# A change to a kernel

A Trainium2 kernel in Tile. Each change is traced through the code before it is run; then its result is given, and at the end why.

## The inputs

From the reference program:

~~~python
D_MODEL = 1024
BATCH = 1
SEQ = 1024
DEPTH = 1
CHUNK = 64
Q_BLOCK = 128
POOL_WIDTH = D_MODEL // 2
POOL_WINDOWS = (2, 4, 8, 16)
N_POOL_GROUPS = len(POOL_WINDOWS)
POOL_GROUP = POOL_WIDTH // N_POOL_GROUPS
SB_HEAD_DIM = 64
SB_HEADS = (D_MODEL // 2) // SB_HEAD_DIM
SB_WIDTH = SB_HEADS * SB_HEAD_DIM
IN_WIDTH = POOL_WIDTH + 3 * SB_WIDTH
N_BRANCHES = 2
D_FF = 4 * D_MODEL
RMS_EPS = 1e-6
kernel_name = "hybrid_pool_stickbreak_block"
_drawn_inputs = setup_inputs
def setup_inputs(seed: int = 0) -> dict:
    key = jax.random.key(seed)
    ks = jax.random.split(key, 20)
    f32 = jnp.float32
    nrm = lambda k, shape, fan_in: jax.random.normal(k, shape, f32) * (fan_in ** -0.5)
    gain = lambda k, n: 1.0 + 0.02 * jax.random.normal(k, (n,), f32)
    return {
        "x": jax.random.normal(ks[0], (BATCH, SEQ, D_MODEL), f32),
        "g_pre_mix": gain(ks[1], D_MODEL),
        "w_in": nrm(ks[2], (D_MODEL, IN_WIDTH), D_MODEL),
        "w_pool_mix": nrm(ks[3], (N_POOL_GROUPS, POOL_GROUP, POOL_GROUP), POOL_GROUP),
        "pool_scale": gain(ks[4], POOL_WIDTH),
        "w_br_pool": nrm(ks[5], (POOL_WIDTH, D_MODEL), POOL_WIDTH),
        "w_br_sb": nrm(ks[6], (SB_WIDTH, D_MODEL), SB_WIDTH),
        "w_gate": nrm(ks[7], (D_MODEL, N_BRANCHES * D_MODEL), D_MODEL),
        "b_gate": 0.01 * jax.random.normal(ks[8], (N_BRANCHES * D_MODEL,), f32),
        "w_out": nrm(ks[9], (D_MODEL, D_MODEL), D_MODEL),
        "g_post_mix": gain(ks[10], D_MODEL),
        "g_pre_mlp": gain(ks[11], D_MODEL),
        "w_up": nrm(ks[12], (D_MODEL, D_FF), D_MODEL),
        "w_down": nrm(ks[13], (D_FF, D_MODEL), D_FF),
        "g_post_mlp": gain(ks[14], D_MODEL),
    }
def setup_inputs(seed=0):
    import zlib
    import numpy as np
    out = dict(_drawn_inputs(seed))
    spreads = {}
    factors = {'g_pre_mix': 3.071,
     'pool_scale': 13.29,
     'b_gate': 23.428,
     'g_post_mix': 10.557,
     'g_pre_mlp': 37.414,
     'g_post_mlp': 60.537}
    for name, (base, spread) in spreads.items():
        noise = np.random.default_rng([zlib.crc32(name.encode()), seed]).standard_normal(out[name].shape)
        drawn = base * np.exp(spread * noise) if base else spread * noise
        out[name] = __import__('jax').numpy.asarray(drawn.astype(out[name].dtype))
    for name, factor in factors.items():
        out[name] = (out[name] * factor).astype(out[name].dtype)
    return out
~~~

## The kernel

This version passes the check below. Parts that the changes do not touch are left out, as marked.

~~~python
import contextlib
import itertools
import concourse.bass as bass
import concourse.tile as tile
from concourse import mybir
F32 = mybir.dt.float32
F32R = mybir.dt.float32r
BF16 = mybir.dt.bfloat16
AF = mybir.ActivationFunctionType
ALU = mybir.AluOpType
PSUM = bass.MemoryType.PSUM
DRAM = bass.MemoryType.DRAM
# ... lines 13 to 16 left out
P = 128
H = 512
NK = 8
# ... lines 20 to 22 left out
O_U = 0
# ... lines 24 to 28 left out
O_UP = O_OUT + N_OUT
# ... lines 30 to 32 left out
class Block:
# ... lines 34 to 42 left out
    def prep(self, key, g, cols=None):
        nc = self.nc
        hi = self.wp.tile([P, 1024], F32R, name="whi", tag="whi", bufs=3)
        lo = self.wp.tile([P, 1024], F32R, name="wlo", tag="wlo", bufs=3)
# ... lines 47 to 65 left out
        self.order = order
# ... lines 67 to 88 left out
        for _ in self.dense_steps(ps, wt, rhs, c0, cn):
# ... lines 90 to 109 left out
        nc.scalar.activation(y, y, AF.Exp, scale=-0.5)
# ... lines 111 to 114 left out
    def channel_sum(self, ps, acc, pool, tag, bufs):
        nc = self.nc
        hi, lo = (pool.tile([P, H], F32R, name=f"acc_{n}", tag=tag, bufs=bufs) for n in ("hi", "lo"))
        nc.scalar.copy(hi, acc)
        nc.vector.tensor_sub(lo, acc, hi.bitcast(F32))
        nc.tensor.matmul(ps, self.ones_r, hi, start=True, stop=False)
        nc.tensor.matmul(ps, self.ones_r, lo, start=False, stop=True)
    def build(self):
# ... lines 123 to 125 left out
        order = [(("u", g), O_U + g) for g in range(4)]
# ... lines 127 to 134 left out
        self.wp = tc.alloc_tile_pool(name="weights", bufs=1, side="left")
        self.big = tc.alloc_tile_pool(name="big", bufs=1, side="left")
        dp = tc.alloc_tile_pool(name="scratch", bufs=1, space=DRAM)
        self.gscr = [dp.tile([P, 1024], F32, name=f"gscr{i}") for i in range(16)]
        self.yscr = [dp.tile([P, 4, 1024], F32, name=f"yscr{j}") for j in range(2)]
# ... lines 140 to 146 left out
        self.vscr = dp.tile([1 + P * NK, H], F32, name="vscr")
        self.sscr = [dp.tile([P, 1024], F32, name=f"sscr{t}") for t in range(NK)]
        self.bscr = [[dp.tile([P, H], F32, name=f"bscr{e}_{h}") for h in range(2)] for e in range(8)]
# ... lines 150 to 168 left out
        self.zps = tc.alloc_tile_pool(name="att_z", bufs=1, space=PSUM)
        self.mx = tc.alloc_tile_pool(name="mx", bufs=1, side="right")
# ... lines 171 to 182 left out
    def phase_in(self):
# ... lines 184 to 229 left out
        for a, b in ((0, 256), (256, 512), (512, 1024)):
            for raw, hi, lo in us:
                nc.scalar.copy(hi[:, a:b], raw[:, a:b])
                nc.vector.tensor_sub(lo[:, a:b], raw[:, a:b], hi[:, a:b].bitcast(F32))
        for k in range(0, NK, 2):
            load(1, k, 2)
        for t, src in zip((self.eye, self.rcnt), self.consts):
            nc.sync.dma_start(t, src)
        nc.gpsimd.memset(self.pad, 0.0)
        nc.gpsimd.dma_start(self.vscr[0:1, :].rearrange("o (p n) -> (o p) n", p=P), self.pad[:, 0:4])
# ... lines 240 to 250 left out
        for _ in range(9):
# ... lines 252 to 255 left out
        for h in range(2):
            hi = self.big.tile([P, NK, H], F32R, name=f"hT_hi{h}", tag=f"big_hi{h}")
            lo = self.big.tile([P, NK, H], F32R, name=f"hT_lo{h}", tag=f"big_lo{h}")
            hT.append((hi, lo))
            for k in range(NK):
                g = self.gn[:, k : k + 1]
                nc.scalar.activation(hi[:, k, :], xs[h][k], AF.Copy, scale=g)
                nc.vector.scalar_tensor_tensor(
                    out=lo[:, k, :], in0=xs[h][k], scalar=g, in1=hi[:, k, :].bitcast(F32),
                    op0=ALU.mult, op1=ALU.subtract,
                )
            for k in range(NK):
                sq = next(squares) if k else accs[h]
# ... lines 269 to 283 left out
        def evac():
            self.turn += 1
            return self.mx.tile([P, H], F32, name="ev", tag=f"m{self.turn % 3}")
# ... lines 287 to 293 left out
        d2 = [self.dps.tile([P, H], F32, name="du", tag="d") for _ in range(2)]
        zu = [self.zps.tile([P, H], F32, name="zu", tag="z", bufs=3) for _ in range(3)]
        zu.append(self.zps.tile([P, H], F32, name="zu", tag="at", bufs=2))
        dst = [d2, zu[:2], zu[2:]]
        gens = [self.dense_steps(dst[g][0], self.weights(("u", g), 0), hT[0]) for g in range(3)]
        for k in range(NK):
            for g in gens:
                next(g)
        for g in gens:
            next(g, None)
        def stats_side():
            yield 2
            stats(0)
            yield 14
# ... lines 308 to 313 left out
        for g in range(3):
            u_out(g, list(enumerate(dst[g])))
# ... lines 316 to 334 left out
        def normed(h, k):
            nc.vector.scalar_tensor_tensor(
                out=xs[h][k], in0=xs[h][k], scalar=self.gn[:, k : k + 1], in1=self.rb[h],
                op0=ALU.mult, op1=ALU.mult,
            )
        ev2 = {}
        def v_out(h, j, d):
            t = 4 * h + j
            if j % 2 == 0:
                self.turn += 1
                ev2[h] = self.mx.tile([P, 2, H], F32, name="ev", tag=f"m{self.turn % 3}")
            s = ev2[h][:, j % 2, :]
            nc.scalar.activation(s, d, AF.Copy, scale=self.rcol[:, t : t + 1])
            nc.scalar.dma_start(self.vscr[1 + t * P : 1 + t * P + P, :], s)
        def v_steps(h, order, banks):
            for m in order:
                wh, wl = vw[m]
                for j in range(4):
                    for i in range(2):
                        k = 2 * m + i
                        a, c = slice(j * P, j * P + P), slice(i * H, i * H + H)
                        self.mm3(
                            banks[j], [(hT[h][0][:, k, a], hT[h][1][:, k, a], wh[:, c], wl[:, c])],
                            m == order[0] and i == 0, m == order[-1] and i == 1,
                        )
                    if m == order[-1]:
                        v_out(h, j, banks[j])
                yield
        banks = [self.zps.tile([P, H], F32, name="dv", tag=t, bufs=n) for t, n in (("z", 3),) * 3 + (("at", 2),)]
        gen = v_steps(0, (0, 1, 2, 3), banks)
        v_weights(1)
        for m in range(4):
            if m < 2:
                v_weights(2 + m)
            next(gen)
            for k in range(2 * m, 2 * m + 2):
                normed(0, k)
        next(gen, None)
        b = [self.big.tile([P, NK, H], F32R, name=f"h_{n}0", tag=f"big_{n}0") for n in ("hi", "lo")]
        self.operand("b11", b, 0)
        self.operand("b21", b, 4)
        for k in range(NK):
            self.fill_operand(("b11", "b21")[k // 4], k % 4, xs[0][k])
        for n in ("t2", "t3", "t4"):
            self.operand(n, [self.tops.tile([P, 4, H], F32R, name=f"h{n}_{i}", tag=f"{n}_{i}") for i in ("hi", "lo")])
        self.sw_pools = [self.tops, None]
        banks = [self.dps.tile([P, H], F32, name="dv", tag="d") for _ in range(2)]
        banks += [self.zps.tile([P, H], F32, name="dv", tag=t, bufs=n) for t, n in (("z", 3), ("at", 2))]
        gen = v_steps(1, (1, 2, 3, 0), banks)
        self.raws = itertools.cycle(range(3))
        first = self.sw_weights(0)
        for m in range(4):
            next(gen)
            if m == 0:
                v_weights(0)
            else:
                next(first)
# ... lines 392 to 397 left out
            nc.vector.scalar_tensor_tensor(
                out=t2, in0=x00[k], scalar=-1.0, in1=t3, op0=ALU.mult, op1=ALU.subtract
            )
            nc.vector.scalar_tensor_tensor(
                out=t4, in0=t2, scalar=-1.0, in1=x01[k], op0=ALU.mult, op1=ALU.subtract
# ... lines 403 to 405 left out
        next(gen, None)
        for g in range(8):
            nc.gpsimd.dma_start(
                self.vlast[64:128, g, :], self.vscr[P : P * NK + 1 : P, 64 * g : 64 * g + 64].rearrange("i d -> d i")
            )
        self.run(first)
        b = [self.big.tile([P, NK, H], F32R, name=f"h_{n}1", tag=f"big_{n}1") for n in ("hi", "lo")]
        self.operand("b22", b, 0)
        self.operand("t1", b, 4)
        with tc.issue_after(self.last_hi), tc.issue_after(self.last_split):
            for k in range(4):
                self.fill_operand("t1", k, x10[k])
# ... lines 418 to 424 stand in the diff
        a, n = (O_G + f, 8) if kind == "g" else (O_QK + 2 * f + (kind == "k"), 4)
        raw = []
        for g in (a, a + n):
            if next(self.raws) < 2 or self.sw_pools[1] is None:
                t = self.wp.tile([P, 1024], F32, name="wraw", tag="wraw", bufs=2)
            else:
                t = self.sw_pools[1].tile([P, 1024], F32, name="wrawx", tag="wrawx")
            nc.sync.dma_start(t, self.w[g])
            raw.append(t)
# ... lines 434 to 439 stand in the diff
        w["a22"] = self.split_weights(a22, pool, f"a{i % 2}", 1, 512)
        nc.vector.tensor_add(a22, a21, a22)
        yield
        nc.vector.tensor_add(a21, a11, a21)
        nc.vector.tensor_add(a11, a11, a22)
        nc.vector.tensor_add(a12, a12, a11)
        yield
        w["sb"] = self.split_weights(r1, pool, f"s{i % 2}", 1)
        yield
        w["sa"] = self.split_weights(r2, self.wp, "w", 3)
    def staged(self, shape, dt, name):
        self.turn += 1
        return self.mx.tile(shape, dt, name=name, tag=f"m{self.turn % 2}")
    def result(self, kind, f, h, t, sign):
        nc = self.nc
        c = slice(h * H, h * H + H)
        if kind == "g":
            nc.scalar.activation(t, t, AF.Sigmoid, bias=self.vt[:, V_BG + f : V_BG + f + 1], scale=sign)
            return nc.scalar.dma_start(self.gscr[f][:, c], t)
        sc = sign * (0.125 if kind == "q" else 1.0)
# ... lines 460 to 462 left out
        hi = self.stage.pop(0)
        nc.scalar.activation(hi, t, AF.Copy, scale=sc)
        nc.vector.scalar_tensor_tensor(
            out=t.bitcast(F32R), in0=t, scalar=sc, in1=hi.bitcast(F32), op0=ALU.mult, op1=ALU.subtract
        )
        parts = (hi.bitcast(F32), t, hi.bitcast(F32)) if kind == "q" else (hi.bitcast(F32), t)
        for b in range(2):
            scr = self.qscr[kind == "k"][2 * f + b]
            for n, e in enumerate(parts):
                nc.gpsimd.dma_start(scr[64 * n : 64 * n + 64, c], e[64 * b : 64 * b + 64])
    def later(self, newbank):
        nc = self.nc
        def whole(n, dt=F32, name="ps"):
            return self.mx.tile([P, 1024], dt, name=name, tag=f"m{n}")
# ... lines 477 to 483 left out
        yield
        yield
        yield
        wmh, wml = (self.rp.tile([P, 4, P], F32R, name=f"wm{n}", tag=f"rb{n}") for n in range(2))
# ... lines 488 to 498 stand in the diff
                cur, n = nxt, 3 - n
                yield
# ... lines 501 to 503 left out
            nc.vector.scalar_tensor_tensor(
                out=cur[:, w:], in0=cur[:, w:], scalar=1.0 / w, in1=u[:, w:], op0=ALU.mult, op1=ALU.subtract
            )
            nc.vector.tensor_mul(cur[:, :w], cur[:, :w], self.rcnt[:, :w])
# ... lines 508 to 515 stand in the diff
                nc.vector.tensor_sub(pq, cur[:, c], ph.bitcast(F32))
# ... lines 517 to 550 stand in the diff
                next(self.wsums)
# ... lines 552 to 557 stand in the diff
    def phase_project(self):
        tc, nc = self.tc, self.nc
        pw = tc.alloc_tile_pool(name="sw", bufs=1, side="right", reuse_waits="tile")
# ... lines 561 to 564 left out
        def newbank():
            pool, tag, n = next(banks)
            return pool.tile([P, H], F32, name="sw", tag=tag, bufs=n)
# ... lines 568 to 582 stand in the diff
        begun = {}
        def begin(i):
            kind, f = self.PAIRS[i]
            w = self.sw[i]
            u, c11 = part("u"), part("c11")
            nc.scalar.copy(u, product(w["a1"], 0, "b11"))
# ... lines 589 to 598 stand in the diff
            nc.vector.tensor_add(u, u, product(w["sb"], 0, "t2"))
            nc.vector.tensor_add(v, u, product(w["sa"], 0, "t3"))
            d = product(w["sa"], 512, "t1")
# ... lines 602 to 604 left out
            if i == len(self.PAIRS) - 2:
                begin(i + 1)
            nc.vector.tensor_add(v, v, product(w["a22"], 0, "t4"))
            self.result(kind, f2, 0, v, -1.0)
# ... lines 609 to 616 stand in the diff
        pw.release()
        self.tops.release()
        self.gp, self.tp, self.qp, self.op, self.sp = (
            tc.alloc_tile_pool(name=n, bufs=1, side="right", reuse_waits="tile")
            for n in ("gt", "att", "qk", "oo", "att_s")
# ... lines 622 to 625 left out
        with tc.issue_after(self.head_load):
            self.fetch(1)
        last = self.head_load
        for h in range(2):
            c = slice(h * H, h * H + H)
            for i in range(0, 4, 2):
                for t, scr in zip(self.y, self.yscr):
                    with tc.issue_after(last):
                        last = nc.sync.dma_start(t[:, i : i + 2, c].bitcast(F32), scr[:, i : i + 2, c]).ins
            with tc.issue_after(last):
                if h == 0:
                    self.load_head(1, 0, self.mx)
                    last = self.head_load
                else:
                    self.load_values(0)
    def fetch(self, n):
        for key in self.fetch_order[: n + 1]:
            if key in self.fetches:
                continue
            kind, e, h = key
            c = slice(h * H, h * H + H)
            if kind == "p":
                self.fetches[key] = self.staged_in(self.gscr[e][:, c])
            else:
                self.fetches[key] = self.staged_in(self.gscr[8 + e][:, c])
# ... lines 651 to 657 stand in the diff
        if pool is None:
            qq = self.qp.tile([P, 2, H], F32R, name="qq", tag="qq", bufs=3)
            k = self.qp.tile([P, 1024], F32R, name="kk", tag="kk", bufs=2)
# ... lines 661 to 663 left out
        c = slice(g * H, g * H + H)
# ... lines 665 to 667 left out
        self.head_load = nc.sync.dma_start(k[:, : c.stop].bitcast(F32), sk[:, : c.stop]).ins
        self.heads[(h, g)] = (qq, k)
    def att_scores(self, h, i):
# ... lines 671 to 675 left out
        tt = slice(j * P, j * P + P)
        past = self.past[:, 1024 - w :]
        low = min(H, w - 2 * P) if w > H else 0
        for c, n in ((low, w - low), (0, low)):
            if n == 0:
                continue
            top = c == low
            cols = slice(c, c + max(256, n))
# ... lines 684 to 686 left out
            if top:
                self.marks.append(m)
            nc.tensor.matmul(zz, qq[:, 1, tt], k[:, cols], start=False, stop=True)
            f = tl[:, c : c + n]
            self.after = nc.scalar.activation(f, z[:, :n], AF.Sigmoid, scale=-1.0)
        f = tl[:, :w]
        nc.vector.tensor_tensor_scan(f[:, ::-1], f[:, ::-1], past[:, ::-1], 1.0, ALU.mult, ALU.max)
        return tl
    def att_steps(self, h, g, a):
        nc = self.nc
        o = self.zps.tile([P, H], F32, name="o", tag="o", bufs=1)
        for s in range(4 * g + 4):
            r0 = max(0, s - 4 * g)
            at = self.zps.tile([P, H], F32, name="at", tag="at", bufs=2)
            hi = self.tp.tile([P, H], F32R, name="ahi", tag="ahi", bufs=2)
            lo = self.tp.tile([P, H], F32R, name="alo", tag="alo", bufs=2)
            for r in range(r0, 4):
                t = nc.tensor.transpose(at[:, r * P : r * P + P], a[r][:, s * P : s * P + P], self.eye)
            self.marks.append(t)
            self.pump(self.w_out)
            c0, c = min(r0, 2) * P, r0 * P
            if r0 == 3:
                nc.gpsimd.memset(hi[:, c0:c].bitcast(F32), 0.0)
                zero = nc.gpsimd.memset(lo[:, c0:c].bitcast(F32), 0.0)
                if g or h > 3:
                    self.sum_pieces(zero, 1 + (g and h > 3))
            nc.scalar.copy(hi[:, c:], at[:, c:])
            nc.vector.tensor_sub(lo[:, c:], at[:, c:], hi[:, c:].bitcast(F32))
            self.att_products()
            self.pending = (h, g, s, o, hi, lo, c0)
            yield
    def att_products(self):
        nc = self.nc
        if self.pending is None:
            return
# ... lines 722 to 728 stand in the diff
            )
        self.marks.append(t)
        if not last:
# ... lines 732 to 734 left out
        for j in range(4):
            a = slice(j * P, j * P + P)
# ... lines 737 to 739 left out
        if b == 0:
            self.outs[(p, g)] = self.gp.tile([P, H], F32, name="oT", tag="oT", bufs=2)
        nc.vector.tensor_add(self.outs[(p, g)][b : b + 64, :], o[0:64, :], u[64:128, :])
        if b:
            self.att_out(p, g)
    def att_out(self, p, g):
        nc = self.nc
        t = self.outs[(p, g)]
# ... lines 748 to 750 left out
        nc.scalar.copy(oh, t)
        nc.vector.tensor_sub(ol, t, oh.bitcast(F32))
        self.oo[(p, g)] = (oh, ol)
    def pump(self, share):
        self.credit += share
        while self.credit >= 1.0 and self.queue:
# ... lines 757 to 760 left out
    def advance(self):
        item = self.queue[0]
        next(item[0])
        item[1] -= 1
        if item[1] == 0:
            self.run(item[0])
            self.queue.pop(0)
    def staged_in(self, src, room=None):
        if room is None:
            t = self.gp.tile([P, H], F32, name="gt", tag="gt", bufs=4)
        else:
            t = self.tp.tile([P, room[1] * P], F32, name="gx", tag=room[0], bufs=2)[:, :H]
        self.nc.sync.dma_start(t, src)
        return t
    def job_pool(self, e, h):
        nc = self.nc
        wh, wl = self.weights(("bp", e - e % 2))
        c = slice(h * H, h * H + H)
# ... lines 779 to 782 left out
        for k in range(4):
            a = slice(e % 2 * H + k * P, e % 2 * H + k * P + P)
            self.mm3(d, [(wh[:, a], wl[:, a], self.y[0][:, k, c], self.y[1][:, k, c])], k == 0, k == 3)
            yield
        nc.vector.tensor_mul(t, t, d)
        nc.sync.dma_start(self.bscr[e][h], t)
    def job_merge(self, e, h):
        nc = self.nc
        wh, wl = self.weights(("bs", h, e - e % 2))
        c = slice(h * H, h * H + H)
        d = self.bank()
        if h == 0:
# ... lines 795 to 816 stand in the diff
        sq = acc if first else pool.tile([P, H], F32, name="sq", tag=tag, bufs=2)
        nc.scalar.activation(sq, d, AF.Square)
        if not first:
            nc.vector.tensor_add(acc, acc, sq)
    def job_out(self, e):
        if e == 0:
            self.mix0 = []
            for i in range(4):
                t = self.mx.tile([P, 2, H], F32, name=f"mix0_{i}", tag=f"m{i}")
                self.mix0 += [t[:, 0, :], t[:, 1, :]]
            self.rb = [self.rp.tile([P, H], F32, name=f"rb{h}", tag=f"rb{h}") for h in range(2)]
        wt = self.weights(("out", 0, e))
        d = self.bank()
        yield from self.dense_steps(d, wt, self.mg[0])
# ... lines 831 to 837 stand in the diff
        self.pin = True
        self.wq = nc.gpsimd
        jobs = [[self.job_pool(e, h), 4] for kind, e, h in self.fetch_order if kind == "p"]
# ... lines 841 to 844 left out
        for g in range(2):
            rows = (3, 2, 1, 0) if g == 0 else (7, 6, 5, 4)
            while self.queue:
# ... lines 848 to 852 left out
            if g == 0:
                for _ in range(8):
                    self.advance()
            for h in range(8):
# ... lines 857 to 859 left out
                for i in rows:
                    a[i] = self.att_scores(h, i)
                    self.pump(rate * cost[i])
                    if out is not None:
                        for _ in range(2 if g and h else 1):
                            next(out, None)
                if out is not None:
# ... lines 867 to 870 left out
                if g == 0 and h == 4:
                    with tc.issue_after(self.head_load):
                        self.load_values(1)
                out = self.att_steps(h, g, [a[i] for i in rows[::-1]])
        while self.queue:
# ... lines 876 to 881 left out
        while self.queue:
# ... lines 883 to 891 left out
    def phase_post(self):
# ... lines 893 to 896 left out
        with tc.issue_after(self.after.ins):
            self.table_inst = nc.scalar.preload_act_table_set(TABLES).ins
# ... lines 899 to 907 left out
        self.hp = tc.alloc_tile_pool(name="h2", bufs=1, side="right", reuse_waits="tile")
# ... lines 909 to 917 left out
        prev = None
        for e in range(8):
            d = self.bank()
            wt = self.weights(("out", 1, e))
            for k, _ in enumerate(self.dense_steps(d, wt, self.mg[1])):
                if k == 3 and prev is not None:
                    self.mix_out(mix1, *prev, acc, prev[0] == 0, ch, "nf")
            prev = (e, d)
        self.mix_out(mix1, *prev, acc, False, ch, "nf")
        self.finish_side()
        self.beside(self.chain(ch, 1, mix1, acc))
    def operand(self, name, t=None, at=0):
        if t is None:
            t = [self.hp.tile([P, 4, H], F32R, name=f"{name}_{n}") for n in ("hi", "lo")]
        self.op7[name] = tuple(x[:, at : at + 4, :] for x in t)
    def fill_operand(self, name, k, src):
        nc = self.nc
        hi, lo = (x[:, k, :] for x in self.op7[name])
        nc.scalar.copy(hi, src)
# ... lines 937 to 942 stand in the diff
        if h == 0:
            r = acc
        else:
            ms = self.ps.tile([P, H], F32, name="ms", tag="ms", bufs=1)
# ... lines 947 to 953 stand in the diff
                with self.tc.issue_after(self.last_lo):
                    nc.vector.scalar_tensor_tensor(
# ... lines 956 to 963 stand in the diff
            nc.gpsimd.dma_start(self.xscr[h][e], m)
            sq = tmp[:, e % 3, :] if e else acc2
            nc.scalar.activation(sq, m, AF.Square)
            if e:
                nc.vector.tensor_add(acc2, acc2, sq)
        yield 28 - early
# ... lines 970 to 975 left out
        def norm(e):
            m = mix[e]
            nc.vector.scalar_tensor_tensor(
                out=m, in0=m, scalar=self.gn[:, V_PRE_MLP + e : V_PRE_MLP + e + 1], in1=self.rb[h],
                op0=ALU.mult, op1=ALU.mult,
            )
            return m
        t = [self.big.tile([P, NK, H], F32R, name=f"b{h}_{n}", tag=f"big_{n}{h}") for n in ("hi", "lo")]
        if h == 0:
# ... lines 985 to 987 left out
            for e in range(8):
                yield 30 + 3 * e
                with self.tc.issue_after(done[-2]) if e > 1 else contextlib.nullcontext():
                    m = norm(e)
                done.append(self.fill_operand(("b11", "b21")[e // 4], e % 4, m))
# ... lines 993 to 995 left out
        for c in ("t2", "t3", "t4"):
            self.operand(c, [self.hp.tile([P, 4, H], F32R, name=f"{c}_{n}", tag=f"{c}_{n}") for n in ("hi", "lo")])
        for k in range(4):
            yield 36 + 14 * k
# ... lines 1000 to 1005 left out
            yield 42 + 14 * k
            self.fill_operand("t2", k, b22)
            self.fill_operand("t3", k, b12)
            yield 46 + 14 * k
# ... lines 1010 to 1012 left out
    def half(self, ps, wt, at, name, start=True, stop=True):
        wh, wl = wt
        oh, ol = self.op7[name]
        for k in range(4):
            a = slice(at + k * P, at + k * P + P)
            self.mm3(ps, [(wh[:, a], wl[:, a], oh[:, k, :], ol[:, k, :])], start and k == 0, stop and k == 3)
            self.tick()
    def pair_raw(self, i):
        raw = []
        big = self.big.tile([P, 4, 1024], F32, name="braw", tag="big_lo0") if i % 2 else None
        for j, f in enumerate(self.pair(i)):
            t = big[:, j, :] if i % 2 else self.wp.tile([P, 1024], F32, name="wraw", tag="wraw", bufs=2)
            ins = self.nc.sync.dma_start(t, self.w[O_UP + f]).ins
            if i == 2:
                self.third = ins
            raw += [t[:, :512], t[:, 512:]]
        return raw
    def split_weights(self, src, pool, tag, bufs, room=1024):
        nc = self.nc
        n = src.shape[-1]
        hi = pool.tile([P, room], F32R, name=f"{tag}hi", tag=f"{tag}hi", bufs=bufs)[:, :n]
        lo = pool.tile([P, room], F32R, name=f"{tag}lo", tag=f"{tag}lo", bufs=bufs)[:, :n]
        self.last_hi = nc.scalar.copy(hi, src).ins
        self.last_split = nc.vector.tensor_sub(lo, src, hi.bitcast(F32)).ins
        return hi, lo
# ... lines 1038 to 1051 left out
    def pair_weights(self, i):
        raw = self.pair_raw(i)
        sums = [self.sum0.tile([P, 1024], F32, name="sums", tag="sums", bufs=2) for _ in range(2)]
# ... lines 1055 to 1059 left out
    def phase_mlp(self):
# ... lines 1061 to 1065 left out
        for n, (i, j) in enumerate([(0, 0), (1, 0), (0, 1), (1, 1)] + [(i, j) for i in range(2, 16) for j in range(2)]):
# ... lines 1067 to 1070 left out
            nc.scalar.copy(t, d)
            nc.sync.dma_start(self.pscr[j][i // 4][:, i % 4, :], t)
            if n == 29:
                raw = self.pair_raw(0)
                sums = [self.sum0.tile([P, 1024], F32, name="sums", tag="sums", bufs=2) for _ in range(2)]
                nxt = {"sb": self.pair_b(raw, sums[0], self.wp, "w", 3)}
                first = self.last_hi
        nxt["a22"] = self.split_weights(raw[3], self.wp, "w", 3)
        nxt["sa"] = self.pair_a(raw, sums[1], self.wp, "w", 3)
        self.finish_side()
        self.ch.release()
        self.mp = mp = tc.alloc_tile_pool(name="up", bufs=1, side="right", reuse_waits="tile")
        def buf(name):
            return mp.tile([P, H], F32, name=name, tag="a", bufs=8)
        def quarter(i):
            if i == 16:
                return None
            t = self.mx.tile([P, 2, H], F32, name="u", tag=f"m{i % 4}")
            t = [t[:, 0, :], t[:, 1, :]]
            for j in range(2):
                nc.scalar.dma_start(t[j], self.pscr[j][i // 4][:, i % 4, :])
# ... lines 1092 to 1100 stand in the diff
            def product(wt, at, name):
                d = self.bank()
# ... lines 1103 to 1109 stand in the diff
                nc.vector.tensor_add(c11, c11, u)
            act_out(f1, 0, c11, c11)
            nc.vector.tensor_sub(u, u, product(w["sb"], 0, "t2"))
# ... lines 1113 to 1126 left out
        self.hp.release()
        self.mx.release()
# ... lines 1129 to 1135 left out
    def weight_sums(self):
        s2, s4 = self.wscr
        for add, out, src in (
            (False, s2, (0, 0)), (True, s2, (1, 0)), (True, s2, (1, 1)), (False, s4, s2), (True, s4, (0, 1)),
        ):
            for q, n in itertools.product(range(4), range(0, P, 64)):
                a = src[q] if isinstance(src, list) else self.dn_w(*src, q)
                a, t = a[n : n + 64], out[q][n : n + 64]
                if add:
                    yield self.nc.gpsimd.dma_start(t, a, accum_op=ALU.add)
                else:
                    yield self.nc.gpsimd.dma_start(t, a)
    def down(self):
        tc, nc = self.tc, self.nc
        mp = tc.alloc_tile_pool(name="mlp", bufs=1, side="right", reuse_waits="tile")
        slots = []
        for n in ("hi0", "lo0", "hi1", "lo1"):
            t = self.big.tile([P, 2, 2048], F32, name=f"slots_{n}", tag=f"big_{n}")
            slots.append((t[:, 0, :].rearrange("p (e n) -> p e n", e=4), t[:, 1, :].rearrange("p (k n) -> p k n", k=4)))
        pairs = [mp.tile([P, 2, H], F32, name=f"ff0_{e}") for e in range(4)]
        ff = [[pairs[e // 2][:, e % 2, :] for e in range(8)], [mp.tile([P, H], F32, name=f"ff1_{e}") for e in range(8)]]
        accs = [mp.tile([P, H], F32, name=f"acc{h}") for h in range(2)]
        for tag, n in (("r", 4), ("xr", 3)):
            mp.tile([P, H], F32, name=tag, tag=tag, bufs=n)
        turn = itertools.count()
        def after(i):
            return tc.issue_after(i) if i else contextlib.nullcontext()
        loaded = [self.third]
        def load_in(out, src):
            with after(loaded[0]):
                loaded[0] = nc.sync.dma_start(out, src).ins
        def ext_b(src, u):
            pool, tag = ((self.wp, "wraw"), (mp, "ext_b"))[next(turn) % 2]
# ... lines 1169 to 1171 left out
        def split(w, b, last):
            out = []
            wpool = (self.wp, "w", 3) if not last else (mp, "z", 2)
            bpool = ((mp, "b", 3) if not last else (mp, "z", 2)) if last_split[0] else (self.wp, "w", 3)
            for src, pool, tag, bufs, shape in ((w, *wpool, "p (e n) -> p e n"), (b, *bpool, "p (k n) -> p k n")):
                n = src.shape[1]
                hi, lo = (
                    pool.tile([P, 1024], F32R, name=f"{tag}{c}", tag=f"{tag}{c}", bufs=bufs).rearrange(shape, **{shape[3]: n})
                    for c in ("hi", "lo")
                )
                with after(last_split[0]):
                    last_split[0] = nc.scalar.copy(hi, src).ins
                with after(last_split[1]):
                    last_split[1] = nc.vector.tensor_sub(lo, src, hi.bitcast(F32)).ins
                out += [hi, lo]
            return out
        last_split = [None, None]
        def sub(out, a, b, op=nc.vector.tensor_sub):
            with after(last_split[1]):
# ... lines 1191 to 1208 left out
        def operands(f, u):
            b = sources[f][1]
            t = slots[u // 2][0]
            while fetched[0] < min(steps.index((f, u)) + (1 if f == "p1" and u < 4 else 5), len(steps)):
                fg, ug = steps[fetched[0]]
                fetched[0] += 1
                if ug % 2 == 0:
                    w, tg = sources[fg][0], slots[ug // 2][0]
                    if isinstance(w, tuple):
                        load_in(tg, w[0][ug // 2])
                        nc.gpsimd.dma_start(tg, w[1][ug // 2], accum_op=ALU.add)
# ... lines 1220 to 1237 left out
        last = {}
        def total(h, e):
# ... lines 1240 to 1243 left out
            if sums[h] == 8:
                last[h] = sq
            elif not first:
                nc.vector.tensor_add(accs[h], accs[h], sq)
        def e1(e, d):
            nc.scalar.copy(ff[0][e], d)
# ... lines 1250 to 1267 left out
        def residual(h, e):
            t = mp.tile([P, H], F32, name="xr", tag="xr", bufs=3)
            nc.gpsimd.dma_start(t, self.xscr[h][e])
            return t
        def norm(h, x1, gap, c=slice(0, H), behind=(None, None), last_part=False):
            at = gap
            yield at
            ms = self.ps.tile([P, H], F32, name="ms", tag="ms", bufs=1)[:, c]
            if h == 0:
                parts = [accs[h][:, c]] + last[h]
                for i, sq in enumerate(parts):
                    done = nc.tensor.matmul(ms, self.ones, sq, start=i == 0, stop=i == len(parts) - 1).ins
            else:
                nc.vector.tensor_add(accs[h], accs[h], last[h])
# ... lines 1282 to 1285 left out
            sums_pe = [self.bank()[:, : c.stop - c.start] for _ in range(n_pe)]
            for d, x in zip(sums_pe, x1 or ()):
                with after(done):
                    nc.tensor.matmul(d, self.eye, x[:, c], start=True, stop=False)
            nxt = None if x1 else residual(h, 0)
            for e in range(8):
                at += gap
                yield at
                if x1:
                    x = x1[e][:, c]
                else:
                    x, nxt = nxt, residual(h, e + 1) if e < 7 else None
# ... lines 1298 to 1317 left out
        def last_tokens(c, ops, side):
# ... lines 1319 to 1323 left out
            for e in range(4):
# ... lines 1325 to 1340 left out
                else:
                    add = nc.vector.tensor_add(accs[0][:, c], accs[0][:, c], sq).ins
# ... lines 1343 to 1375 left out
        side, behind = None, [None, None]
# ... lines 1377 to 1421 left out
~~~

## The check

Each version is built for the chip and then run in the instruction-level simulator with its race detector on. The run must end, and the outputs must be finite and agree with the reference within bounds. A version can fail by a data race, a semaphore race, a deadlock, NaN or inf, wrong values, a read of memory that it has not written, or a refusal by the build. The simulator fills memory that was never written with NaN and refuses most reads of bytes that still belong to an earlier tile. Tile gives a tile its slot at its first write; tiles of one tag take their slots in the order in which the code first writes them, while other ready work may be reordered; a deadlock over slots is found when the kernel is built.

## Change 1, to the kernel above

~~~diff
--- before.py
+++ after.py
@@ -418,7 +418,7 @@
             for k in range(4):
                 self.fill_operand("b22", k, x11[k])
         pa.release()
-    PAIRS = [("g", i) for i in range(5)] + [("q", 0), ("k", 0), ("q", 1), ("k", 1)] + [("g", i) for i in range(5, 8)]
+    PAIRS = [("g", i) for i in range(7)] + [("q", 0), ("k", 0), ("q", 1), ("k", 1), ("g", 7)]
     def sw_weights(self, i):
         nc = self.nc
         kind, f = self.PAIRS[i]
@@ -434,6 +434,8 @@
         r1, r2 = raw
         a11, a12, a21, a22 = r1[:, :512], r1[:, 512:], r2[:, :512], r2[:, 512:]
         w = self.sw[i] = {}
+        for _ in range(3 * (i > 0)):
+            yield
         w["a1"] = self.split_weights(r1, self.wp, "w", 3)
         yield
         pool = self.sw_pools[i % 2]
@@ -488,11 +490,14 @@
         nc.scalar.copy(wmh, wm)
         nc.vector.tensor_sub(wml, wm, wmh.bitcast(F32))
         yield
-        n = 1
+        n, late = 1, None
         for g in range(4):
             u = cur = nxt_u
             for i in range(g + 1):
                 sh = 1 << i
+                if late is not None:
+                    nc.scalar.dma_start(self.yscr[1][:, g - 1, :], late)
+                    late = None
                 nxt = whole(n, name="win")
                 nc.vector.tensor_add(nxt[:, sh:], cur[:, sh:], cur[:, : 1024 - sh])
                 nc.vector.tensor_copy(nxt[:, :sh], cur[:, :sh])
@@ -508,8 +513,17 @@
             nc.vector.tensor_sub(cur[:, :w], cur[:, :w], u[:, :w])
             yield
             sc = self.vt[:, V_PSC + g : V_PSC + g + 1]
-            for h in range(2):
+            d = None
+            for h in range(3):
                 c = slice(h * H, h * H + H)
+                if d is not None:
+                    a = slice(h * H - H, h * H)
+                    nc.scalar.activation(cur[:, a].bitcast(F32R), d, AF.Copy, scale=sc)
+                    nc.vector.scalar_tensor_tensor(
+                        out=u[:, a].bitcast(F32R), in0=d, scalar=sc, in1=cur[:, a], op0=ALU.mult, op1=ALU.subtract
+                    )
+                if h == 2:
+                    break
                 pp = self.mx.tile([P, 2, H], F32R, name="pp", tag=f"m{n}")
                 ph, pq = pp[:, 0, :], pp[:, 1, :]
                 nc.scalar.copy(ph, cur[:, c])
@@ -517,34 +531,35 @@
                 yield
                 d = newbank() if h else self.zps.tile([P, H], F32, name="dm", tag="o", bufs=1)
                 self.mm3(d, [(wmh[:, g, :], wml[:, g, :], ph, pq)])
-                nc.scalar.activation(cur[:, c].bitcast(F32R), d, AF.Copy, scale=sc)
-                nc.vector.scalar_tensor_tensor(
-                    out=u[:, c].bitcast(F32R), in0=d, scalar=sc, in1=cur[:, c], op0=ALU.mult, op1=ALU.subtract
-                )
+                yield
+            nc.scalar.dma_start(self.yscr[0][:, g, :], cur)
+            late = u
+            yield
+        nc.scalar.dma_start(self.yscr[1][:, 3, :], late)
+        def v_load(t):
+            p = self.mx.tile([P, 2, H], F32, name="vpair", tag=f"m{2 + t % 2}")
+            for j in range(2):
+                nc.scalar.dma_start(p[:, j, :], self.vscr[t * P + j : t * P + j + P, :])
+            return p
+        yield
+        yield
+        pairs = [v_load(t) for t in range(2)]
+        yield
+        yield
+        yield
+        for t in range(NK):
+            p = pairs[t]
+            lo, hi = p[:, 0, :], p[:, 1, :]
+            nc.vector.tensor_sub(lo, lo, hi)
+            yield
+            nc.scalar.copy(hi.bitcast(F32R), lo)
+            nc.vector.tensor_sub(lo.bitcast(F32R), lo, hi)
+            if 0 < t < NK - 1:
+                pairs.append(v_load(t + 1))
+            yield
+            nc.gpsimd.dma_start(self.sscr[t], p.rearrange("p n x -> p (n x)"))
             yield
             yield
-            for t, scr in zip((cur, u), self.yscr):
-                nc.scalar.dma_start(scr[:, g, :], t)
-            yield
-        for t in range(NK):
-            n = 0 if t in (5, 7) else 2
-            p = self.mx.tile([P, 2, H], F32, name="vpair", tag=f"m{n}")
-            for j in range(2):
-                nc.scalar.dma_start(p[:, j, :], self.vscr[t * P + j : t * P + j + P, :])
-            yield
-            yield
-            yield
-            e = p[:, 0, :]
-            nc.vector.tensor_sub(e, e, p[:, 1, :])
-            e = e.rearrange("p (h x) -> p h x", h=8)
-            v = self.mx.tile([P, 8, P], F32R, name="vs", tag=f"m{n + 1}")
-            nc.scalar.copy(v[:, :, 0:64], e)
-            nc.vector.tensor_sub(v[:, :, 64:128], e, v[:, :, 0:64].bitcast(F32))
-            nc.gpsimd.dma_start(self.sscr[t], v.rearrange("p h x -> p (h x)").bitcast(F32))
-            yield
-            if t < 5:
-                yield
-                yield
     def sum_pieces(self, behind, n):
         with self.tc.issue_after(behind.ins):
             for _ in range(n):
@@ -552,6 +567,22 @@
     def sum_piece_with(self, ins):
         info = mybir.DependencyInfo(mybir.DependencyClass.Sync, mybir.DependencyReason.DATA)
         self.tc.add_manual_dep(next(self.wsums).ins, ins.name, info, reason="weight sums")
+    def in_order(self):
+        traced, engines = self.nc.cur_bb.bb.instructions, ("PE", "DVE", "Activation", "Pool")
+        info = mybir.DependencyInfo(mybir.DependencyClass.NoSync, mybir.DependencyReason.DATA)
+        last, prev = traced[-1], {}
+        yield
+        while True:
+            traced = self.nc.cur_bb.bb.instructions
+            start = next(k for k in reversed(range(len(traced))) if traced[k] is last) + 1
+            for i in traced[start:]:
+                if i.engine.name not in engines:
+                    continue
+                if i.engine in prev:
+                    self.tc.add_manual_dep(i, prev[i.engine], info, reason="in order")
+                prev[i.engine] = i.name
+            last = traced[-1]
+            yield
     def run(self, gen):
         for _ in gen:
             pass
@@ -568,15 +599,14 @@
         bg = self.later(newbank)
         next(bg)
         count = itertools.count()
-        nxt = iter(())
+        nxt = []
         def product(w, at, name):
             d = newbank()
             self.half(d, w, at, name)
-            next(nxt, None)
+            for gen in nxt:
+                next(gen, None)
             next(bg, None)
             c = next(count)
-            if c % 6 == 5 and c < 36:
-                next(bg, None)
             if c % 3 == 2 and c < 36:
                 self.sum_piece_with(self.last_mm)
             return d
@@ -589,10 +619,14 @@
             nc.vector.tensor_add(c11, u, product(w["a1"], 512, "b21"))
             self.result(kind, f, 0, c11, 1.0)
             begun[i] = u
+        order = self.in_order()
         for i, (kind, f1) in enumerate(self.PAIRS):
+            next(order)
             f2 = f1 + (8 if kind == "g" else 2)
             w = self.sw[i]
-            nxt = self.sw_weights(i + 1) if i + 1 < len(self.PAIRS) else iter(())
+            nxt[:-1] = []
+            if i + 1 < len(self.PAIRS):
+                nxt.append(self.sw_weights(i + 1))
             if i not in begun:
                 begin(i)
             u, v, c22 = begun[i], part("v"), part("c22")
@@ -609,8 +643,9 @@
             nc.vector.tensor_add(u, u, product(w["sb"], 512, "b22"))
             self.result(kind, f1, 1, u, 1.0)
         self.run(bg)
+        next(order)
         self.v = [
-            self.big.tile([P, 4, 8, P], F32R, name=f"v{i}", tag=f"big_{n}1") for i, n in enumerate(("hi", "lo"))
+            self.big.tile([P, 4, 2, 8, 64], F32R, name=f"v{i}", tag=f"big_{n}1") for i, n in enumerate(("hi", "lo"))
         ]
         self.y = [self.big.tile([P, 4, 1024], F32R, name=f"y{n}", tag=f"big_{n}0") for n in ("hi", "lo")]
         self.load_head(0, 0, self.mx)
@@ -651,7 +686,7 @@
     def load_values(self, g):
         for t in range(4):
             self.nc.sync.dma_start(
-                self.v[g][:, t].rearrange("p h x -> p (h x)").bitcast(F32), self.sscr[4 * g + t]
+                self.v[g][:, t].rearrange("p n h x -> p (n h x)").bitcast(F32), self.sscr[4 * g + t]
             )
     def load_head(self, h, g, pool=None):
         nc = self.nc
@@ -722,7 +757,7 @@
         h, g, s, o, hi, lo, c0 = self.pending
         self.pending = None
         last = s == 4 * g + 3
-        v = self.v[s // 4][:, s % 4, h, :]
+        v = self.v[s // 4][:, s % 4, :, h, :]
         for part in (hi, lo):
             t = nc.tensor.matmul(
                 o[:, c0:], v, part[:, c0:], start=s == 0 and part is hi, stop=last and part is lo
@@ -795,22 +830,36 @@
             self.fetch(self.fetch_order.index(("m", e, 0)) + 1)
             t = self.fetches["m", e, 0]
         else:
-            room = {4: ("T1", 6), 5: ("T1", 6), 6: ("T0", 5), 7: ("T0", 5)}.get(e)
-            t = self.staged_in(self.gscr[8 + e][:, c], room)
+            room = {2: ("T1", 6), 3: ("T0", 5), 4: ("ahi", 4), 5: ("alo", 4)}.get(e)
+            t, q = (self.staged_in(s, room) for s in (self.gscr[8 + e][:, c], self.bscr[e][h]))
         for k in range(4):
             a = slice(e % 2 * H + k * P, e % 2 * H + k * P + P)
             oh, ol = self.oo[(k, h)]
             self.mm3(d, [(wh[:, a], wl[:, a], oh, ol)], k == 0, k == 3)
             yield
         nc.vector.tensor_mul(t, t, d)
-        nc.gpsimd.dma_start(t, self.bscr[e][h], accum_op=ALU.add)
+        if h:
+            nc.vector.tensor_add(t, t, q)
+        else:
+            nc.gpsimd.dma_start(t, self.bscr[e][h], accum_op=ALU.add)
         if h not in self.mg:
             self.mg[h] = [
                 self.big.tile([P, NK, H], F32R, name=f"mg_{n}{h}", tag=f"big_{n}{h}") for n in ("hi", "lo")
             ]
-        hi, lo = self.mg[h]
-        nc.scalar.copy(hi[:, e, :], t)
-        nc.vector.tensor_sub(lo[:, e, :], t, hi[:, e, :].bitcast(F32))
+        self.merged.append((e, h, t))
+        if h or e == 7:
+            self.merge_split()
+            self.merge_split()
+        elif e:
+            with self.tc.issue_after(self.after.ins):
+                self.merge_split()
+    def merge_split(self):
+        nc = self.nc
+        if self.merged:
+            e, h, t = self.merged.pop(0)
+            hi, lo = self.mg[h]
+            nc.scalar.copy(hi[:, e, :], t)
+            nc.vector.tensor_sub(lo[:, e, :], t, hi[:, e, :].bitcast(F32))
     def mix_out(self, mix, e, d, acc, first, pool, tag):
         nc = self.nc
         nc.scalar.copy(mix[e], d)
@@ -831,7 +880,7 @@
         self.mix_out(self.mix0, e, d, self.rb[0], e == 0, self.sp, "sq")
     def phase_attention(self):
         tc, nc = self.tc, self.nc
-        self.oo, self.mg, self.outs = {}, {}, {}
+        self.oo, self.mg, self.outs, self.merged = {}, {}, {}, []
         self.bank = lambda: self.dps.tile([P, H], F32, name="dbr", tag="d")
         self.credit, self.queue = 0.0, []
         self.pending = None
@@ -937,6 +986,12 @@
         return nc.vector.tensor_sub(lo, src, hi.bitcast(F32)).ins
     def chain(self, ch, h, mix, acc):
         nc = self.nc
+        xr = []
+        for i, n in enumerate(("hi", "lo")[: 2 - 2 * h]):
+            t = self.hp.tile([P, 4, H], F32, name=f"xr{h}_{n}", tag=f"t4_{n}")
+            for j in range(2):
+                nc.gpsimd.dma_start(t[:, 2 * j : 2 * j + 2, :], self.x[h][:, 4 * i + 2 * j : 4 * i + 2 * j + 2, :])
+            xr += [t[:, j, :] for j in range(4)]
         tmp = self.hp.tile([P, 4, H], F32, name=f"tmp{h}", tag="t3_hi")
         early = 5 * (h == 0)
         yield 3
@@ -947,7 +1002,8 @@
             self.channel_sum(ms, acc, ch, "nf", 2)
             r = self.rstd(ms, ch, None, bufs=1, b=tmp[:, 3, :])
         acc2 = ch.tile([P, H], F32, name="acc2", bufs=1)
-        for n in range(11):
+        lag = 3 * h
+        for n in range(8 + lag):
             if n < 8:
                 yield 6 - early + 3 * n
                 m = mix[n]
@@ -956,8 +1012,11 @@
                         out=m, in0=m, scalar=self.gn[:, V_POST_MIX + n : V_POST_MIX + n + 1], in1=r,
                         op0=ALU.mult, op1=ALU.mult,
                     )
-                nc.gpsimd.dma_start(m, self.x[h][:, n, :], accum_op=ALU.add)
-            e = n - 3
+                    if h == 0:
+                        nc.vector.tensor_add(m, m, xr[n])
+                if h:
+                    nc.gpsimd.dma_start(m, self.x[h][:, n, :], accum_op=ALU.add)
+            e = n - lag
             if e < 0:
                 continue
             m = mix[e]
@@ -1092,9 +1151,9 @@
             return t
         with tc.issue_after(first):
             ps = quarter(0)
-        behind = self.last_hi
         for i in range(16):
             w = nxt
+            behind = self.last_hi
             if i < 15:
                 nxt = self.pair_weights(i + 1)
             f1, f2 = self.pair(i)
@@ -1103,7 +1162,7 @@
                 self.half(d, wt, at, name)
                 return d
             u, c11 = ps
-            with tc.issue_after(behind) if i == 0 else contextlib.nullcontext():
+            with tc.issue_after(behind):
                 ps = quarter(i + 1)
             v, c22 = buf("v"), buf("c22")
             with tc.issue_after(self.last_split):
~~~

### Trace

**Step 1. The diff in order.**
- `PAIRS`: seven g pairs, four q/k pairs, then g 7.
- `sw_weights`: three extra yields for i > 0.
- `later`: u's store deferred through `late`; PSUM evacuation one yield later; new `v_load` ring on m2/m3; `sscr` now holds two 512-wide planes.
- `in_order`: same-engine NoSync edges in traced order.
- `product`: steps a list of generators; the extra `next(bg)` is gone.
- `self.v`, `load_values`, `att_products`: layout [P, 4, 2, 8, 64].
- `job_merge`: rooms T1, T0, ahi, alo; a second staged tile `q`; splits queued in `self.merged`.
- `chain`: `xr` in hp tags t4_hi/t4_lo; `lag`.
- MLP: `behind` taken each trip.

**Step 2. Are weights ready when used?** Generator i+1 has eight resumes: 1 loads raw, 2 and 3 are idle, 4 makes a1, 5 a22, 6 the sums, 7 sb, 8 sa.
- Pair 0 has 7 products, so resumes 1 to 7 run. `nxt[:-1] = []` keeps that generator, and pair 1's first product gives resume 8. sa is first used by the fourth product, so it is written by then.
- Pair 10 makes five products before `begin(11)`; a1 of 11 came at resume 4. Two products in `begin` and two after give resumes 6 to 9, so sa of 11 is finished inside pair 10.
- Raw tiles: in pair i+1, `for gen in nxt` runs the older generator first, so r2 is read before the next load's DMA is traced.

**Step 3. Tag "w", 3 slots, in write order a1(0), sa(0), a1(1), sa(1), a1(2).** sa(1) takes a1(0)'s slot, last read by pair 0's second product. a1(2), in pair 1, takes sa(0)'s, last read by pair 0's fifth. sa(11), in pair 10, takes a1(10)'s, read only in `begin(10)`. The tags `a{i % 2}` and `s{i % 2}` alternate and replace i-2. No reader of an old tile follows the new first write.

**Step 4. Can the window tiles collide with q/k staging on m0/m1?** Yields in `later`: four printed before the groups, then g+1, 1, 4 and 1 per group, giving 7+8+9+10 = 34. The groups end at about resume 39 plus any hidden yields in lines 477 to 483. The first q result follows 49+2 = 51 products, near resume 52. The margin is about 13; the hidden lines are few. After the groups only m2/m3 are used by `later`. The old order reached q after 37 products plus six extras, with a smaller margin.

**Step 5. Window tags by hand.** g=0: nxt in m1, pp in m2. g=1: m2, m1, pp in m2. g=2: m2, m1, m2, pp in m1. g=3: m1, m2, m1, m2, pp in m1. Each new tile follows the last traced use of the previous holder; `cur`'s store precedes the next group. `late` is stored at i=0 of the next group at index g-1 (0, 1, 2), and index 3 after the loop. The tag of `nxt_u` is in lines left out, but lines 501 to 503 lie after that i=0 store, so u(g-1) has its last reader before a later u load.

**Step 6. Delayed evacuation.** At h=1, a = 0:512 and `d` is the o bank; at h=2, a = 512:1024 and `d` is the newbank, then break. `pq` for h=1 reads cur[:, 512:], which the h=0 evacuation did not touch. Between mm3 and evacuation one product bank is taken, and its own evacuation does not depend on dm. The bank cycle is left out; even a short one would reuse a bank only after its traced reader. Each instruction still reads one PSUM tensor.

**Step 7. The v ring.** Loads 0 to m2, 1 to m3. At t=0 none; t=1 loads 2 into m2, after sscr[0]'s store was traced; t=6 loads 7 into m3, after sscr[5]'s; t=7 none. Eight pairs. Plane 0 ends as v minus rounded v, plane 1 as rounded v: `hi` is overwritten only after the first subtraction has consumed it.

**Step 8. Does the swapped plane order break attention?** Previously columns 0:64 were the rounded part and 64:128 the remainder; now the reverse. The stationary view `[:, s % 4, :, h, :]` is [128, 2, 64], partition from dim 0, 128 columns, free step 512. `load_values` flattens (n h x), matching `"p n x -> p (n x)"`. The output adds `o[0:64]` and `u[64:128]`; a sum of two parts does not care which half holds which, with vlast on 64:128 as before. Lines 737 to 739, which form u, are left out. The stationary operand's F32R bytes arrive through the same bitcast DMA.

**Step 9. Does `in_order` close a cycle?** Each edge goes from an instruction to the previously traced one on its engine, the argument order of `sum_piece_with`, where the later DMA waits on the matmul. Data and slot waits found above also point backwards in trace order, so a cycle needs a tile whose use follows its successor's first write; steps 3 to 7 found none. The search `traced[k] is last` needs stable objects from the instruction list; the printed lines do not show that.

**Step 10. Merge.** h=0: e=0 splits none, e=1..6 split e-1, e=7 splits 6 and 7; `job_out` comes after. With gt at four slots, job e holds t(e-1), t(e), t(e+1); the slot four tiles back was split earlier. h=1: each job flushes itself. t and q take two slots of gt, T1, T0, ahi or alo, all `bufs=2`. Could a room still be wanted by attention? Job e=0 already reads `self.oo[(3, 1)]`, which exists only after the last `att_products`, and the h=1 jobs run in order of e, so e≥2 follows every transpose and product.

**Step 11. Chain and MLP.** For h=0, xr has eight slices, two DMAs into each of t4_hi and t4_lo, covering x rows 0:8. They fit the [P, 4, H] 4-byte tag. They are read by n=7, before the second chain allocates operand t4. lag 0 gives e=n after the add; for h=1 lag 3 gives the old loop, range 11. Yields stay increasing: 22, then 23. `behind` is always an earlier scalar copy, so its edge points back.

**Step 12. Weighing.** No fault followed from the printed lines. The riskiest new access is the generator-split weight w["sa"], read in the pair after its raw load; resume 8, on that pair's first product, closes it. What remains is the hidden staging, bank lists and the identity search in `in_order`. The forecast is that the version passes.

Verdict before the run: it passes the check (chance of passing: 80 in 100).

### Result

The version was refused by the build.

~~~text
AssertionError: matmul: the stationary operand (lhsT) lowers to [[4096, 128], [512, 2], [1, 64]], which must be a [K, M] pattern with exactly one free dimension (got 3 dims including the partition dim); slice or rearrange lhsT so its free dims merge (the compiler back end: "RHS AP can only have one free dimension")
  line 177, in build: self.phase_attention()
  line 914, in phase_attention: next(out, None)
  line 750, in att_steps: self.att_products()
  line 762, in att_products: t = nc.tensor.matmul(
~~~

## Trying a fix

The build refuses the `lhsT` of the matmul in `att_products`, reached from `att_steps`. The change declares each `self.v` tile as `[P, 4, 2, 8, 64]`: 4 * 2 * 8 * 64 = 4096 elements per partition, hence `[4096, 128]`. The view `[:, s % 4, :, h, :]` keeps the plane dim, step 8 * 64 = 512 and count 2, and `[1, 64]`. A step of 512 cannot merge with a run of 64, so two free dims remain where the stationary operand may have one. A repair can put the two 64-wide parts of a head side by side in SBUF. The planes in `sscr` can stay as the new ring stores them: `load_values` can interleave them with one DMA per plane, leaving the in-place arithmetic and the Pool stores untouched. No other printed matmul operand has this split view.

~~~diff
--- before.py
+++ after.py
@@ -646,5 +646,5 @@
         next(order)
         self.v = [
-            self.big.tile([P, 4, 2, 8, 64], F32R, name=f"v{i}", tag=f"big_{n}1") for i, n in enumerate(("hi", "lo"))
+            self.big.tile([P, 4, 8, P], F32R, name=f"v{i}", tag=f"big_{n}1") for i, n in enumerate(("hi", "lo"))
         ]
         self.y = [self.big.tile([P, 4, 1024], F32R, name=f"y{n}", tag=f"big_{n}0") for n in ("hi", "lo")]
@@ -686,7 +686,9 @@
     def load_values(self, g):
         for t in range(4):
-            self.nc.sync.dma_start(
-                self.v[g][:, t].rearrange("p n h x -> p (n h x)").bitcast(F32), self.sscr[4 * g + t]
-            )
+            for n in range(2):
+                self.nc.sync.dma_start(
+                    self.v[g][:, t, :, 64 * n : 64 * n + 64].bitcast(F32),
+                    self.sscr[4 * g + t][:, n * H : n * H + H].rearrange("p (h x) -> p h x", h=8),
+                )
     def load_head(self, h, g, pool=None):
         nc = self.nc
@@ -758,5 +760,5 @@
         self.pending = None
         last = s == 4 * g + 3
-        v = self.v[s // 4][:, s % 4, :, h, :]
+        v = self.v[s // 4][:, s % 4, h, :]
         for part in (hi, lo):
             t = nc.tensor.matmul(
~~~

The stationary view becomes 128 adjacent elements, one free dim, with remainder in columns 0:64 and rounded part in 64:128; the output still adds both halves. The tile stays at 4096 elements per partition. Each DMA has matching `[128, 8, 64]` sides, and the loads rise from 4 to 8 per call. The main risk is elsewhere: the refusal came before the merge, chain and MLP changes were built, and before any deadlock or race could show. Chance of passing: 73 in 100.

The patched version passed the check.

The run confirms the patch: the build accepts the operand, and the race detector and output bounds passed, though the patched version was not run on a chip. It removes the refused pattern. The ring, its plane stores and `in_order` stay. It gives up the flat load: there are two DMAs per `t`, with runs of 64 elements on the SBUF side. The planes could also be interleaved at the store into `sscr`, but that was not run.

## Why change 1 failed

The deciding rule comes from the message: `lhsT` is a `[K, M]` pattern with exactly one free dimension, so free dims that do not merge are refused even when they total 128 columns. Before the change the tile was `[P, 4, 8, P]`, and `self.v[s // 4][:, s % 4, h, :]` took a head's 128 adjacent elements. The `vs` tile had already written both parts of each head side by side.

On a chip. The build refuses this version, so no program exists and nothing reaches a chip.

The trace in hindsight. Step 8 went wrong. It wrote "[128, 2, 64], partition from dim 0, 128 columns, free step 512" and so had the refused pattern in hand. It then tested only the numerics and the load order. It took for granted that a stationary operand may have two free dims as long as they total 128 columns, and named no rule for that. The old slice was one run of 128, and that difference was the thing to question.

Step 12 then passed over this operand and named `w["sa"]` as the riskiest access. Step 8's numerical point held: the patched version keeps the remainder in columns 0:64 and the rounded part in 64:128, and its outputs passed. The counts in steps 2, 4, 5 and 7 hold on recount. Step 10 has a slip that decides nothing: it gives `bufs=2` to all five tags, but `staged_in` gives `gt` `bufs=4`. Step 11 has another: the yields of `chain` do not all increase, because for h = 0 `yield 3` is followed by `yield 6 - early + 3 * n`, which is 1 at n = 0. The change leaves both yields as they were.

To carry over. When a change re-lays a tile that feeds a matmul as the stationary operand, write out the sliced pattern as step and count pairs and check that its free dims merge into one; the right column total is not enough.
